# A change to a kernel

A Trainium2 kernel in raw Bass. Each change is traced through the code before it is run; then its result is given, and at the end why.

## The inputs

From the reference program:

~~~python
D_MODEL = 1024
BATCH = 1
SEQ = 512
DEPTH = 2
GRID_W = 64
CTX_LEN = 256
N_MIXERS = 3
CHUNK = 64
CONV_K = 3
Q_BLOCK = 128
ROPE_BASE = 10000.0
EPS = 1e-6
ADA_CHUNKS = 6
GDN_HEADS = 8
GDN_HEAD_K = 128
GDN_HEAD_V = 128
GDN_KW = GDN_HEADS * GDN_HEAD_K
GDN_VW = GDN_HEADS * GDN_HEAD_V
GDN_IN = 2 * GDN_KW + 2 * GDN_VW + 4 * GDN_HEADS
SSD_INNER = 2 * D_MODEL
SSD_HEAD_DIM = 64
SSD_HEADS = SSD_INNER // SSD_HEAD_DIM
SSD_GROUPS = 8
SSD_STATE = 128
SSD_GN = SSD_GROUPS * SSD_STATE
SSD_CONV_CH = SSD_INNER + 2 * SSD_GN
SSD_IN = SSD_INNER + SSD_CONV_CH + 2 * SSD_HEADS
MLA_HEADS = 16
MLA_NOPE = 64
MLA_ROPE = 32
MLA_V = 64
MLA_Q_RANK = 768
MLA_KV_RANK = 256
MLA_IN = MLA_Q_RANK + MLA_KV_RANK + MLA_ROPE
N_EXPERTS = 16
EXPERT_FF = 1024
EC_CAPACITY = 2
F32 = jnp.float32
FOX_HEADS = 8
FOX_HEAD_DIM = 64
FOX_WIDTH = FOX_HEADS * FOX_HEAD_DIM
POOL_WINDOWS = (2, 4, 8, 16)
POOL_GROUPS = len(POOL_WINDOWS)
POOL_WIDTH = D_MODEL - FOX_WIDTH
LRU_WIDTH = D_MODEL
def setup_inputs(seed=0):
    out = dict(first_inputs(seed))
    for name, value in second_inputs(seed + 1).items():
        if name != "x":
            out[name + "_2"] = value
    return out
def setup_inputs(seed=0):
    import zlib
    import numpy as np
    out = dict(_drawn_inputs(seed))
    spreads = {}
    factors = {'gdn_norm_g': 2.979,
     'ssd_conv_b': 3.357,
     'ssd_d': 3.058,
     'od_b_a_2': 58.953,
     'od_b_x_2': 25.003,
     'norm2_g': 2.932}
    for name, (base, spread) in spreads.items():
        noise = np.random.default_rng([zlib.crc32(name.encode()), seed]).standard_normal(out[name].shape)
        drawn = base * np.exp(spread * noise) if base else spread * noise
        out[name] = __import__('jax').numpy.asarray(drawn.astype(out[name].dtype))
    for name, factor in factors.items():
        out[name] = (out[name] * factor).astype(out[name].dtype)
    return out
~~~

## The kernel

This version passes the check below. Parts that the changes do not touch are left out, as marked.

~~~python
from contextlib import ExitStack, contextmanager
import numpy as np
import concourse.bass as bass
from concourse import mybir
F32 = mybir.dt.float32
U32 = mybir.dt.uint32
ALU = mybir.AluOpType
ACT = mybir.ActivationFunctionType
AX = mybir.AxisListType
P = 128
D = 1024
KT = D // P
# ... lines 13 to 15 left out
TC, TX = NC // P, NX // P
TT = TC + TX
EPS = 1e-6
SLOT = 4096
GH, GK = 8, 128
SH, SP_, SG, SN = 32, 64, 8, 128
SR = SH // SG
SI = SH * SP_
NE, FF = 16, 1024
CAPX, CAPC = 2 * NX // NE, 2 * NC // NE
CAP = CAPX + CAPC
FH, FD = 8, 64
# ... lines 28 to 32 left out
GROUP = 32
TILES = P // GROUP
ORDER = (tuple(range(TT)), tuple(reversed(range(TC))) + tuple(reversed(range(TC, TT))))
class Marks:
# ... lines 37 to 40 left out
    def at(self, step, name):
        return step * len(self.names) + self.names.index(name) + 1
class Ring:
# ... lines 44 to 50 left out
        self.slot, self.before, self.times, self.turn = [], [], [], []
        self.last, self.count, self.turns, self.wide, self.next = {}, {}, {}, 0, 0
    def plan(self, name, source, wide=False, slot=None):
        n = len(self.loads)
        if slot is None:
            slot = self.next
            self.next = (slot + 1) % self.slots
        if wide:
            if self.wide % (2 * self.slots) >= self.slots:
                slot += self.slots
            self.wide += 1
        self.index[name] = n
        self.loads.append(source if isinstance(source, tuple) else (source,))
        self.slot.append(slot)
        self.before.append(self.last.get(slot))
        self.count[slot] = self.count.get(slot, 0) + len(self.loads[n])
        self.times.append(self.count[slot])
        self.turns[slot] = self.turns.get(slot, 0) + 1
        self.turn.append(self.turns[slot])
        self.last[slot] = n
# ... lines 71 to 75 left out
    def parts(self, n):
        slot, sources = self.slot[n], self.loads[n]
        if len(sources) == 1:
            return [self.part(slot, sources[0].shape)]
        _, a, b = sources[0].shape
        whole = self.place(slot)[:, 0:len(sources) * a * b].rearrange("p (a m b) -> p a m b", m=len(sources), b=b)
        return [whole[:, :, m, :] for m in range(len(sources))]
    def view(self, name):
        n = self.index[name]
        sources = self.loads[n]
        if len(sources) == 1:
            return self.parts(n)[0]
        _, a, b = sources[0].shape
        return self.place(self.slot[n])[:, 0:len(sources) * a * b].rearrange("p (a m b) -> p a m b", m=len(sources), b=b)
    def wait(self, pe, name):
        n = self.index[name]
        pe.wait_ge(self.arrived[self.slot[n]], 16 * self.times[n])
    def done(self, engine, name):
        n = self.index[name]
        engine.wait_ge(self.used[self.slot[n]], self.turn[n])
    def used_up(self, name):
        return self.used[self.slot[self.index[name]]]
    def feed(self, sp, last):
        end = -1 if last is None else self.index[last]
        while self.issued < len(self.loads):
            n = self.issued
            before, slot = self.before[n], self.slot[n]
            if (before is not None and before > end) or (slot >= self.slots and self.extra is None):
                break
            if before is not None:
                sp.wait_ge(self.used[slot], self.turn[before])
            for target, source in zip(self.parts(n), self.loads[n]):
                sp.dma_start(target, source).then_inc(self.arrived[slot], 16)
            self.issued += 1
class Core:
    def __init__(self, nc, ctx, dram):
        self.nc, self.ctx, self.dram = nc, ctx, dram
        self.bank = [ctx.enter_context(nc.psum_tensor(f"bank{i}", [P, 512], F32)) for i in range(8)]
        self.stages, self.buffers = 0, 0
    def sb(self, ctx, name, *shape):
        self.buffers += 1
        return ctx.enter_context(self.nc.sbuf_tensor(f"{name}_b{self.buffers}", [P, *shape], F32))
# ... lines 118 to 135 left out
def constants(core):
    nc, ctx, dram = core.nc, core.ctx, core.dram
    core.ident = core.sb(ctx, "ident", P)
    core.ones = core.sb(ctx, "ones", P)
    core.tri = core.sb(ctx, "tri", 2, P)
    core.strict = core.sb(ctx, "strict", 2, P)
    core.level = core.sb(ctx, "level", len(LEVELS), P)
    core.iota = core.sb(ctx, "iota", 2 * CAPX)
    core.zero = core.sb(ctx, "zero", 1)
    core.eps = core.sb(ctx, "eps", 1)
    pieces, at = {}, 0
    for name, _ in VECTORS:
# ... lines 148 to 151 left out
    core.cols = core.sb(ctx, "cols", groups * P)
    core.col0 = {name: first for name, (first, _) in pieces.items()}
    width = {n: int(np.prod(dram[n].shape)) for n in HEADED}
    heads = core.sb(ctx, "heads", sum(width.values()))
    core.head, first = {}, 0
    for n in HEADED:
        core.head[n] = heads[:, first:first + width[n]]
        first += width[n]
    core.c2 = core.sb(ctx, "c2", KT, 2)
    copies = []
    for name, (first, n) in pieces.items():
        source, done = flat_rows(dram[name]), 0
# ... lines 164 to 168 left out
    with ExitStack() as own:
        rows = core.sb(own, "vector_rows", groups, P)
        with core.stage("rows_loaded", "rows_blank", "made", "turned", "copied") as (
# ... lines 172 to 183 left out
            def _(pool):
# ... lines 185 to 200 left out
                for n, s in enumerate(LEVELS):
                    view = core.level[:, n, :].rearrange("p (b s) -> p b s", s=2 * s)
# ... lines 203 to 206 left out
                for n, s in enumerate(LEVELS):
                    view = core.level[:, n, :].rearrange("p (b s) -> p b s", s=2 * s)
# ... lines 209 to 229 left out
            @block.scalar
            def _(act):
                act.wait_ge(copied, 1)
                for i, name in enumerate(("c", "c_ctx")):
                    first = core.col0[name]
                    act.activation(core.c2[:, :, i], core.cols[:, first:first + KT], ACT.Silu)
# ... lines 236 to 294 stand in the diff
        def _(sp):
            if last_load is not None:
                core.ring.feed(sp, last_load)
            for target, source in beside:
                sp.dma_start(target, source).then_inc(loaded, 16)
            if beside:
# ... lines 301 to 316 left out
def norm_turn(core, X, hT, tiles, factor, shift, xn, last_load):
    nt = len(tiles)
    with ExitStack() as own, core.stage("squared", "rooted", "scaled", "turned", "moved") as (
# ... lines 320 to 328 left out
        def _(act):
            for i, t in enumerate(tiles):
                last = act.activation(xn[:, i, :], X[:, i, :], ACT.Square, accum_out=ss[:, i:i + 1])
            last.then_inc(squared, 1)
# ... lines 333 to 335 left out
        def _(dve):
# ... lines 337 to 344 left out
            for k in range(KT):
                at = 0
                for run in runs:
# ... lines 348 to 350 left out
                    dve.tensor_scalar(hT[:, k, at:at + w], core.bank[n % 8][:, 0:w], factor(k, run[0]), b,
                                      ALU.mult, ALU.add).then_inc(moved, 1)
# ... lines 353 to 355 left out
        def _(pe):
            n = 0
            pe.wait_ge(scaled, 2 + nt)
            for k in range(KT):
                i = 0
                for run in runs:
                    if n >= 8:
                        pe.wait_ge(moved, n - 7)
# ... lines 364 to 372 left out
def load_x(core, X, source):
    with core.stage("loaded") as (block, loaded):
        @block.sync
        def _(sp):
            parts = input_parts(core, X) if source is None else [(X, source)]
            for target, part in parts:
                sp.dma_start(target, part).then_inc(loaded, 16)
            sp.wait_ge(loaded, 16 * len(parts))
CV = T + 2
# ... lines 382 to 399 stand in the diff
            core.ring.feed(sp, last_load)
        @block.gpsimd
        def _(pool):
            pool.memset(raw[:, :, 0:1], 0.0)
            pool.memset(raw[:, :, NC + 1:NC + 3], 0.0)
            pool.memset(raw[:, :, CV + 1:CV + 2], 0.0).then_inc(stored, 1)
        @block.tensor
        def _(pe):
            def post(n):
                _, _, _, kind, _ = jobs[n]
                if kind == "unit":
                    pe.wait_ge(squared, n + 1)
                    if n >= 2:
                        pe.wait_ge(link, 2 * (n - 1))
# ... lines 414 to 416 left out
                    last.then_inc(posted, 1)
                elif kind == "turn":
                    pe.wait_ge(activated, n + 1)
                    if n >= 2:
                        pe.wait_ge(link, 2 * (n - 1))
                    for h, (a, b) in enumerate(turn_runs):
                        for t in range(a, b):
                            last = pe.transpose(core.bank[4 + 2 * (n % 2) + h][:, (t - a) * P:(t - a + 1) * P],
                                                sl[:, n % 2, chunk_cols(t):chunk_cols(t) + P], core.ident[:])
                    last.then_inc(posted, 1)
            names = [j[0] for j in jobs]
            for n, (name, c, _, _, _) in enumerate(jobs):
                if n == 0 or names[n - 1] != name:
                    core.ring.wait(pe, name)
# ... lines 431 to 437 stand in the diff
                                         start=(k == 0), stop=(k == KT - 1))
                last.then_inc(projected, 1)
                if n == N - 1 or names[n + 1] != name:
                    pe.wait_ge(projected, n + 1)
                    pe.sem_inc(core.ring.used_up(name), 1)
                if n >= 1:
                    post(n - 1)
# ... lines 445 to 460 stand in the diff
                out = target if kind == "plain" else sl[:, n % 2, :]
                act.activation(out, cv[:, n % 2, :], ACT.Silu,
                               bias=bias(ch) if bias else 0.0).then_inc(activated, 1)
                if kind == "unit":
                    act.wait_ge(posted, n + 1)
                    if n >= 1:
                        act.wait_ge(link, 2 * n)
# ... lines 468 to 471 left out
                    last.then_inc(rooted, 1)
        @block.vector
        def _(dve):
            for n, (_, _, ch, kind, target) in enumerate(jobs):
                r, y = raw[:, n % 2, :], cv[:, n % 2, :]
                dve.wait_ge(padded, n + 1)
                if n >= 2:
                    dve.wait_ge(activated, n - 1)
                dve.tensor_scalar(y, r[:, 1:CV + 1], taps(1, ch), None, ALU.mult).then_inc(convolved, 1)
                dve.wait_ge(convolved, 3 * n + 1)
                dve.scalar_tensor_tensor(out=y, in0=r[:, 0:CV], scalar=taps(0, ch), in1=y, op0=ALU.mult,
                                         op1=ALU.add).then_inc(convolved, 1)
                dve.wait_ge(convolved, 3 * n + 2)
                dve.scalar_tensor_tensor(out=y, in0=r[:, 2:CV + 2], scalar=taps(2, ch), in1=y, op0=ALU.mult,
                                         op1=ALU.add).then_inc(convolved, 1)
                if kind == "unit":
                    goal, scale = target
                    x = sl[:, n % 2, :]
                    dve.wait_ge(activated, n + 1)
                    if n >= 1:
                        dve.wait_ge(posted, n)
                    dve.tensor_tensor(sq[:], x, x, ALU.mult).then_inc(squared, 1)
                    dve.wait_ge(rooted, n + 1)
                    dve.reciprocal(rt[:], rt[:]).then_inc(link, 1)
                    dve.wait_ge(link, 2 * n + 1)
                    dve.scalar_tensor_tensor(out=goal, in0=x, scalar=scale, in1=rt[:], op0=ALU.mult,
                                             op1=ALU.mult).then_inc(link, 1)
                elif kind == "turn":
                    dve.wait_ge(posted, n + 1)
# ... lines 501 to 506 stand in the diff
        self.lane = 32 if n <= 32 else 64
        self.tiles = P // self.lane
        self.runs = [(i * (tokens // len(banks)), (i + 1) * (tokens // len(banks))) for i in range(len(banks))]
        self.banks = [core.bank[b] for b in banks]
        self.pad = core.sb(own, "narrow_weight", KT, self.lane)
        self.pick = core.sb(own, "narrow_pick", n)
        self.parts = core.sb(own, "narrow_parts", tokens)
    def lay(self, dve, laid):
        if self.n < self.lane:
            dve.memset(self.pad[:], 0.0).then_inc(laid, 1)
        dve.tensor_reduce(self.pick[:], self.core.ident[:].rearrange("p (q i) -> p i q", i=self.lane)[:, 0:self.n, :],
                          AX.X, ALU.add).then_inc(laid, 1)
    def fill(self, dve, laid, w):
        if self.n < self.lane:
            dve.wait_ge(laid, 2)
            dve.tensor_copy(self.pad[:, :, 0:self.n], w).then_inc(laid, 1)
    def ready(self, pe, laid):
        pe.wait_ge(laid, 3 if self.n < self.lane else 1)
    def multiply(self, pe, w, hT, multiplied):
        weight = self.pad if self.n < self.lane else w
        for (a, b), bank in zip(self.runs, self.banks):
# ... lines 528 to 533 left out
        for r, ((a, b), bank) in enumerate(zip(self.runs, self.banks)):
            dve.wait_ge(multiplied, r + 1)
            dve.tensor_copy(self.parts[:, a:b], bank[:, 0:b - a]).then_inc(copied, 1)
    def turn(self, pe, acc, copied):
        for r, (a, b) in enumerate(self.runs):
            pe.wait_ge(copied, r + 1)
            for t in range(a // P, b // P):
                last = pe.matmul(acc[:, t, :], self.parts[:, t * P:(t + 1) * P], self.pick[:], start=True, stop=True)
        return last
# ... lines 543 to 551 left out
def decays(core, hT, load, H, bias, a_log, dec, with_beta, last_load):
    n = 2 * H
    first = n if with_beta else 0
# ... lines 555 to 621 left out
GQ = 4
def delta_scan(core, qT, kT, V, O, dec, h0, last_load):
# ... lines 624 to 637 left out
    with ExitStack() as own, core.stage("pe_f", "pe_b", "dve_f", "dve_b", "act_f", "act_b", "pool_f", "pool_b",
# ... lines 639 to 650 left out
        U = core.sb(own, "d_u", 2, GQ, P)
        C = core.sb(own, "d_ct", 2, GQ, TOP)
# ... lines 653 to 676 left out
        def wait(engine, marks, s, name):
            engine.wait_ge(marks.sem, marks.at(s, name))
# ... lines 679 to 798 left out
        def _(act):
            for s in steps():
                for d in (FWD, BWD):
# ... lines 802 to 806 left out
                    for h in range(GQ):
                        last = act.activation(G[:, d, h, :], B[d][0][:, h, :], ACT.Abs, scale=-1.0,
                                              bias=dec.cum[:, t, d, h0 + h:h0 + h + 1])
# ... lines 810 to 919 left out
BLOCK_PLACE = {1: (0, 0), 2: (1, 0), 6: (1, 1), 5: (2, 0), 7: (2, 1), 3: (3, 0), 4: (3, 1)}
# ... lines 921 to 924 left out
def gemm_seven(core, src, groups, tiles, evac, last_load, T, on_scalar=False):
    nt = len(tiles)
    pairs = nt // 2
    half = pairs * P
    ring = core.ring
    HN = 256
# ... lines 931 to 933 left out
    with ExitStack() as own, core.stage("token_sums", "weight_sums", "plain", "product", "combined", "first_copied",
# ... lines 935 to 937 left out
        C = core.sb(own, "product_parts", 2 if on_scalar else 1, 7, HN)
        first = core.sb(own, "first_product", 2, 1, HN)
        def tokens(i):
            _, _, _, h, at = loads[i]
            a, b = slice(0, half), slice(half, 2 * half)
            return src[:, at:at + h, a], src[:, at + h:at + 2 * h, a], src[:, at:at + h, b], src[:, at + h:at + 2 * h, b]
        def sums(i):
            _, _, _, h, at = loads[i]
            k = slice(at // 2, at // 2 + h)
            return S[:, 0, k], S[:, 1, k], tokens(i)[2], S[:, 2, k]
        def weights(i):
            _, _, load, h, _ = loads[i]
# ... lines 950 to 959 left out
        def _(pe):
            for u, (i, p) in enumerate(units):
                j, r, load, h, _ = loads[i]
# ... lines 963 to 982 left out
                for x in PRODUCT_ORDER:
# ... lines 984 to 988 left out
                    bank, side = BLOCK_PLACE[x]
# ... lines 990 to 1091 left out
def add_gated(X, gate, tmp, width=512):
    def evac(dve, linked, j, r, t, bank):
        cols = slice(j * width, (j + 1) * width)
# ... lines 1095 to 1100 left out
        target = M[:, t, j * 512:(j + 1) * 512]
# ... lines 1102 to 1105 left out
def swiglu_up(core, hT, hid, T, loads, last_load):
    HK, HN = KT // 2, NX // 2
    PRODUCTS = 7
    units = []
    for g, u, f0, tiles in loads:
        for name, part in ((g, "gate"), (u, "up")):
            units += [(name, part, f0 + c, c, c + 2 == tiles) for c in range(0, tiles, 2)]
    with ExitStack() as own, core.stage("token_sums", "weight_sums", "product", "combined", "activated", "stored",
# ... lines 1114 to 1117 left out
        C = core.sb(own, "swiglu_parts", 2, 7, HN)
        first = core.sb(own, "swiglu_first", 2, 1, HN)
# ... lines 1120 to 1268 left out
        jobs = [("ev_u", c, U[:, c, lead:]) for c in range(4)] + [("ev_q", c, QT[:, c, :]) for c in range(4)]
# ... lines 1270 to 1333 left out
    bias = core.head["ev_b_f_2"]
# ... lines 1335 to 1407 left out
            def turn(u):
                h, t = units[u]
                pe.wait_ge(normed, u + 1)
                if u >= 2:
                    pe.wait_ge(moved, u - 1)
                for j in range(t + 1):
                    last = pe.transpose(core.bank[3 + u % 2][:, j * P:(j + 1) * P], Pr[:, u % 2, j * P:(j + 1) * P],
                                        core.ident[:])
                last.then_inc(turned, 1)
# ... lines 1417 to 1496 left out
    tiles = LD // P
    taps = core.col0["od_conv_w_2"]
# ... lines 1499 to 1509 left out
        load = [f"od_in{2 + c // 4}" for c in range(KT)] + [f"od_in{c // 4}" for c in range(KT)]
# ... lines 1511 to 1634 left out
def route(core, hT, sets, layer, rows, row_parts, gates, last_load):
# ... lines 1636 to 1638 left out
    with ExitStack() as own, core.stage("summed", "dve_done", "exped", "turned", "link", "back", "laid",
# ... lines 1640 to 1683 left out
        def _(dve):
# ... lines 1685 to 1705 left out
            for tiles, cap, first, _ in sets:
                cols = slice(at, at + len(tiles) * P)
                source = affT[0:NE, cols]
                for n in range(cap // 8):
# ... lines 1710 to 1712 left out
                    if n < cap // 8 - 1:
                        target = left[0:NE, n % 2, cols]
# ... lines 1715 to 1738 left out
COLS = D // TILES
# ... lines 1740 to 1754 left out
def moe(core, layer, parts, rows, row_parts, gates, gate, last_load):
    ring = core.ring
# ... lines 1757 to 1759 left out
    target = core.x_dram.rearrange("t (c n) -> (t c) n", n=COLS)
    lanes = [slice(c * GROUP, (c + 1) * GROUP) for c in range(TILES)]
    with ExitStack() as own, core.stage("fetched_even", "fetched_odd", "tokens_turned", "tokens_moved", "activated",
# ... lines 1763 to 1771 left out
        hT = core.sb(own, "moe_hidT", groups, COLS // P, P)
        out = core.sb(own, "moe_out", 2, groups, COLS)
        og = core.sb(own, "moe_out_gate", 2, COLS)
        turn = (core.bank[4], core.bank[5])
# ... lines 1776 to 1929 left out
HG = SG // 2
def ssd_scan(core, BT, CT, XS, Y, dec, g0, last_load):
    PE_BACK, DVE_BACK = ["bturn", "state"], ["te", "fade", "state"]
    PE_FRONT, ACT_FRONT, DVE_FRONT, POOL_FRONT = ["rows", "cb"], ["gap", "decay", "rowexp"], ["cbm", "w"], ["cs", "xd"]
    with ExitStack() as own, core.stage(
# ... lines 1935 to 1957 left out
        bank = [[core.bank[4 * d + i] for i in range(4)] for d in (FWD, BWD)]
        units = [(s, g) for s in range(TT) for g in range(HG)]
        first = TC * HG
        def wait(engine, marks, u, name):
            engine.wait_ge(marks.sem, marks.at(u, name))
# ... lines 1963 to 1968 left out
        def head(x, d, t, g, r):
            at = SR * (g0 + g) + r
# ... lines 1971 to 2028 left out
        def _(act):
            for u in range(len(units)):
# ... lines 2031 to 2038 left out
                for d in (FWD, BWD):
                    t, g, _ = place(u + 1, d)
                    wait(act, pef[d], f, "rows")
                    for r in range(SR):
                        last = act.activation(G[:, d, r, :], four(bank[d][0])[:, r, :], ACT.Abs, scale=-1.0,
                                              bias=head(dec.cum, d, t, g, r))
# ... lines 2045 to 2103 left out
def vector_ops(core, ops, last_load=None):
# ... lines 2105 to 2157 left out
def head_norm(core, O, Z):
    with ExitStack() as own, core.stage("link", "rooted") as (block, link, rooted):
        sq = core.sb(own, "head_squares", TT * GH, GK)
        ss = core.sb(own, "head_sums", TT * GH)
        rows = O.rearrange("p t h c -> p (t h) c")
        @block.vector
        def _(dve):
# ... lines 2165 to 2168 left out
            dve.tensor_scalar(ss[:], ss[:], 1.0 / GK, EPS, ALU.mult, ALU.add).then_inc(link, 1)
            dve.wait_ge(rooted, 1)
            dve.reciprocal(ss[:], ss[:]).then_inc(link, 1)
            dve.wait_ge(link, 4)
            dve.tensor_tensor(rows, rows, ss[:].unsqueeze(2).to_broadcast([P, TT * GH, GK]), ALU.mult) \
                .then_inc(link, 1)
            dve.wait_ge(link, 5)
            dve.tensor_tensor(rows, rows, Z.rearrange("p t (h c) -> p (t h) c", c=GK), ALU.mult)
        @block.scalar
        def _(act):
            act.wait_ge(link, 3)
            act.activation(ss[:], ss[:], ACT.Sqrt).then_inc(rooted, 1)
def store(core, target, source):
    with core.stage("stored") as (block, stored):
        @block.sync
        def _(sp):
            sp.dma_start(target, source).then_inc(stored, 16)
            sp.wait_ge(stored, 16)
def by_k(w, a, b, r0=0, r1=None):
    r1 = w.shape[0] if r1 is None else r1
    return w[r0:r1, a:b].rearrange("(k p) n -> p k n", p=P)
def plan(core):
    ring, dram = core.ring, core.dram
    def columns_of(name, w, count, first=0, width=512):
        for j in range(count):
            a = first + j * width
            ring.plan(f"{name}{j}", by_k(w, a, min(a + width, w.shape[1])))
# ... lines 2196 to 2199 left out
    def experts(layer):
        ring.plan(f"router{layer}", by_k(dram["router_w"][layer], 0, NE))
        for e, part in expert_order():
            ring.plan(f"moe{layer}_{e}_{part}", expert_load(core, layer, e, part), wide=True)
    def swiglu(layer):
        for j in range(-(-DFF // 512)):
            for part in ("gate", "up"):
# ... lines 2207 to 2223 stand in the diff
    for half in range(2):
        columns_of(f"ssd_x{half}_", w, 2, SI + half * (SI // 2))
        ring.plan(f"ssd_b{half}", by_k(w, 2 * SI + half * 512, 2 * SI + half * 512 + 512))
        ring.plan(f"ssd_c{half}", by_k(w, 2 * SI + sn + half * 512, 2 * SI + sn + half * 512 + 512))
    columns_of("ssd_z", w, SI // 512)
    row_groups("ssd_out", dram["ssd_w_out"][0], D)
# ... lines 2230 to 2238 left out
    columns_of("ev_out", dram["ev_w_out_2"][0], 2)
    swiglu(0)
    for j in (2, 3):
        ring.plan(f"od_in{j}", by_k(dram["od_w_in_2"][0], j * 512, (j + 1) * 512))
    ring.plan("od_ax", tuple(by_k(dram[part][0].rearrange("h d e -> (h d) e"), 0, LD)
                             for part in ("od_w_a_2", "od_w_x_2")))
    for j in (0, 1):
# ... lines 2246 to 2251 stand in the diff
    hT = core.sb(own, "hT", KT, T)
    with ExitStack() as inner:
        X = core.sb(inner, "X", TT, D)
        xn = core.sb(inner, "xn", TT, D)
        load_x(core, X[:], source)
        norm_turn(core, X, hT, list(range(TT)), lambda k, t: core.factor[:, 0, k, int(t < TC)].unsqueeze(1),
                  lambda k, t: core.mod[:, k, int(t < TC)].unsqueeze(1), xn, last_load)
# ... lines 2259 to 2265 stand in the diff
            dec.beta = core.sb(scans, "gdn_beta", TT, 2, GH)
            decays(core, hT, "gdn_gates", GH, core.head["gdn_dt_bias"], core.head["gdn_a_log"], dec, True,
                   "gdn_gates")
            taps, tiles = core.col0["gdn_conv_w"], 3 * GH
            for half in range(2):
                h0 = half * GQ
                with ExitStack() as scan:
                    qT = core.sb(scan, "qT", GQ, CV)
                    kT = core.sb(scan, "kT", GQ, CV)
                    V = core.sb(scan, "V", TT, GQ, P)
                    jobs = []
                    for n, (part, kind) in enumerate((("q", "unit"), ("k", "unit"), ("v", "turn"))):
                        for h in range(GQ):
                            target = ((qT[:, h, :], GK ** -0.5), (kT[:, h, :], 1.0), V[:, :, h, :])[n]
# ... lines 2280 to 2286 stand in the diff
            gemm_seven(core, hT[:], [[(f"gdn_z{j}", KT)] for j in range(2)], range(TT),
                       lambda act, linked, j, r, t, part: act.activation(
                           Z[:, t, j * 512:(j + 1) * 512], part, ACT.Silu), "gdn_z1", block_sums(core, sums),
                       on_scalar=True)
        head_norm(core, O[:], Z[:])
        oT = hT
        runs = [range(0, TC), range(TC, TT)]
        turn_all(core, lambda k, t: O[:, t, k, :], lambda k, run: oT[:, k, run[0] * P:(run[-1] + 1) * P],
                 lambda k: columns(core, "gdn_norm_g", 0, 1), GH, runs, "gdn_z1")
        X = core.sb(own, "X", TT, D)
        gate = core.sb(own, "gate", 2, D)
        tmp = core.sb(own, "gated", 512)
        gate_rows(core, gate, 2, beside=input_parts(core, X[:]))
        gemm_seven(core, oT[:], [[(f"gdn_out{j}", KT)] for j in range(2)], range(TT),
                   add_gated(lambda t: X[:, t, :], gate, tmp), "gdn_out1", as_block_sums(Z[:]))
# ... lines 2302 to 2308 stand in the diff
            decays(core, hT, "ssd_dt", SH, core.head["ssd_dt_bias"], core.head["ssd_a_log"], dec, False, "ssd_dt")
            vector_ops(core, [lambda dve: dve.tensor_tensor(dec.to_end[:], dec.to_end[:], dec.step[:], ALU.mult)])
            taps, tiles = core.col0["ssd_conv_w"], (SI + 2 * SG * SN) // P
            for half in range(2):
                with ExitStack() as scan:
# ... lines 2314 to 2317 left out
                    jobs = [(f"ssd_x{half}_{c // 4}", c % 4, half * 8 + c, "turn", xs[:, :, c * P:(c + 1) * P])
# ... lines 2319 to 2352 left out
        X = core.sb(own, "X", TX, D)
        gate = core.sb(own, "gate", 2, D)
        tmp = core.sb(own, "gated", 512)
        gate_rows(core, gate, 2, beside=[(X[:], token_major(core.x_dram[NC:, :]))])
# ... lines 2357 to 2360 left out
def token_major(x):
    return x.rearrange("(t p) n -> p t n", p=P)
def moe_layer(core, layer, tiles):
    nt = len(tiles)
    first_row = tiles[0] * P
    sets = [(list(range(TC, TT)), CAPX, 0, NC)]
    parts = [(0, 0, CAPX)]
    if nt == TT:
        sets.insert(0, (list(range(TC)), CAPC, CAPX, 0))
        parts.append((1, CAPX, CAPC))
    before = "gdn_out1" if layer == 0 else "ssd_out1_1"
    with ExitStack() as own:
        core.ring.extra = core.sb(own, "weight_ring_extra", core.ring.slots, SLOT)
        rows = own.enter_context(core.nc.sbuf_tensor(f"slot_rows_{layer}", [P, NE], U32))
        groups = sum(cap for _, cap, _, _ in sets) // GROUP
        row_parts = own.enter_context(core.nc.sbuf_tensor(f"slot_row_parts_{layer}", [P, groups, NE], U32))
        gates = core.sb(own, "slot_gates", groups, NE)
        with ExitStack() as routing:
            hT = core.sb(routing, "hT", KT, nt * P)
            with ExitStack() as norm:
                X = core.sb(norm, "X", nt, D)
                xn = core.sb(norm, "xn", nt, D)
                load_x(core, X[:], token_major(core.x_dram[first_row:, :]))
                norm_turn(core, X, hT, tiles, lambda k, t: core.factor[:, 1, k, int(t < TC)].unsqueeze(1),
                          lambda k, t: core.mod[:, 3 * KT + k, int(t < TC)].unsqueeze(1), xn, before)
                store(core, token_major(core.h_dram[first_row:, :]), xn[:])
            route(core, hT, sets, layer, rows, row_parts, gates, f"router{layer}")
        gate = core.sb(own, "gate", 2, D)
        gate_rows(core, gate, 5, f"router{layer}")
        moe(core, layer, parts, rows, row_parts, gates, gate, f"moe{layer}_{NE - 1}_down1")
        core.ring.extra = None
# ... lines 2392 to 2394 left out
def swiglu_layer(core, X, layer, before):
    with ExitStack() as own:
        hT = core.sb(own, "hT", KT, NX)
        M = core.sb(own, "mixed", TX, D)
# ... lines 2399 to 2409 left out
def even_layer(core, X):
    with ExitStack() as own:
        hT = core.sb(own, "hT", KT, NX)
        M = core.sb(own, "mixed", TX, D)
        plain_norm(core, X, hT, M, "mix_pre_g_2", 0, f"moe1_{NE - 1}_down1")
        catT = core.sb(own, "mixedT", KT, NX)
        with ExitStack() as inner:
            QT = core.sb(inner, "qT", 4, NX)
            KTt = core.sb(inner, "kT", 4, NX)
            U = core.sb(inner, "u", len(WINDOWS), WINDOWS[-1] + NX)
            V = core.sb(inner, "v", TX, FH * FD)
# ... lines 2421 to 2428 left out
def odd_layer(core, X):
    with ExitStack() as own:
        hT = core.sb(own, "hT", KT, NX)
        M = core.sb(own, "mixed", TX, D)
# ... lines 2433 to 2442 left out
def final_norm(core, X):
    with ExitStack() as own:
# ... lines 2445 to 2447 left out
        load_x(core, gain[:], core.dram["final_norm_g"].partition_broadcast(P))
        rms_rows(core, lambda t: X[:, t, :], junk[:], inv[:], TX, D)
        vector_ops(core, [lambda dve, t=t: dve.scalar_tensor_tensor(
            out=X[:, t, :], in0=X[:, t, :], scalar=inv[:, t:t + 1], in1=gain[:], op0=ALU.mult, op1=ALU.mult)
            for t in range(TX)])
def program(nc, dram, out):
# ... lines 2454 to 2469 stand in the diff
            X = core.sb(own, "X", TX, D)
            load_x(core, X[:], token_major(core.x_dram[NC:, :]))
            final_norm(core, X)
            even_layer(core, X)
            swiglu_layer(core, X, 0, "ev_out1")
# ... lines 2475 to 2484 left out
def kernel(**inputs):
# ... lines 2486 to 2488 left out
    arrays, dram = {}, {}
    for name in INPUTS:
        a = np.ascontiguousarray(inputs[name])
        arrays[f"in_{name}"] = a
        dram[name] = nc.dram_tensor(f"in_{name}", a.shape, F32, kind="ExternalInput").ap()
# ... lines 2494 to 2497 left out
~~~

## The check

Each version is built for the chip and then run in the instruction-level simulator with its race detector on. The run must end, and the outputs must be finite and agree with the reference within bounds. A version can fail by a data race, a semaphore race, a deadlock, NaN or inf, wrong values, a read of memory that it has not written, or a refusal by the build. The simulator fills memory that was never written with NaN and refuses most reads of bytes that still belong to an earlier tile.

## Change 1, to the kernel above

~~~diff
--- before.py
+++ after.py
@@ -236,59 +236,65 @@
 def columns(core, name, index=0, count=KT):
     first = core.col0[name] + index * count
     return core.cols[:, first:first + count]
-def ada(core, layer):
-    mod = core.mod
-    tiles = 6 * D // 512
+ADA_TILES = 6 * D // 512
+ADA_FIRST = 4
+def ada_multiply(core, pe, bank, name):
+    w = core.ring.view(name)
+    for k in range(KT):
+        group = slice(GROUP * (k % TILES), GROUP * (k % TILES) + GROUP)
+        last = pe.matmul(bank[group, :], core.c32[:, k, :], w[:, k, :], start=(k < TILES), stop=(k >= KT - TILES))
+    return last
+def ada_turn(core, pe, target, rows):
+    for c in range(4):
+        last = pe.matmul(target[:, 2 * c:2 * c + 2], rows[:, c * P:(c + 1) * P], core.ada_pick[:], start=True, stop=True)
+    return last
+def ada_bias(core, layer, first, last):
+    at = core.col0["ada_b"] + 48 * layer
+    return core.cols[:, at + first:at + last].unsqueeze(2).to_broadcast([P, last - first, 2])
+def ada_factor(core, dve, layer, n):
+    norm, chunk = (("norm1_g", 1), ("norm2_g", 4))[n]
+    g = columns(core, norm, layer).unsqueeze(2).to_broadcast([P, KT, 2])
+    return dve.scalar_tensor_tensor(out=core.factors[layer][:, n, :, :],
+                                    in0=core.mods[layer][:, chunk * KT:(chunk + 1) * KT, :], scalar=1.0, in1=g,
+                                    op0=ALU.add, op1=ALU.mult)
+def ada(core):
+    mod = core.mods[0]
     with ExitStack() as own, core.stage("moved", "m", "turned", "laid") as (block, moved, m, turned, laid):
-        rows = core.sb(own, "ada_rows", 6 * D)
-        c32 = core.sb(own, "c_padded", KT, GROUP)
-        pick = core.sb(own, "ada_pick", 2)
+        rows = core.sb(own, "ada_rows", ADA_FIRST, 512)
         @block.sync
         def _(sp):
-            core.ring.feed(sp, f"ada{layer}_{tiles - 1}")
+            core.ring.feed(sp, f"ada0_{ADA_FIRST - 1}")
         @block.tensor
         def _(pe):
             def turn(j):
                 pe.wait_ge(moved, j + 1)
-                for c in range(4 * j, 4 * j + 4):
-                    last = pe.matmul(core.bank[7][:, 2 * c:2 * c + 2], rows[:, c * P:(c + 1) * P], pick[:],
-                                     start=True, stop=True)
-                if j == tiles - 1:
+                last = ada_turn(core, pe, core.bank[7][:, 8 * j:8 * j + 8], rows[:, j, :])
+                if j == ADA_FIRST - 1:
                     last.then_inc(turned, 1)
             pe.wait_ge(laid, 3)
-            for j in range(tiles):
-                name = f"ada{layer}_{j}"
+            for j in range(ADA_FIRST):
+                name = f"ada0_{j}"
                 core.ring.wait(pe, name)
-                w = core.ring.view(name)
-                if j >= 4:
-                    pe.wait_ge(moved, j - 3)
-                for k in range(KT):
-                    group = slice(GROUP * (k % 4), GROUP * (k % 4) + GROUP)
-                    last = pe.matmul(core.bank[j % 4][group, :], c32[:, k, :], w[:, k, :],
-                                     start=(k < 4), stop=(k >= 4))
-                last.then_inc(core.ring.used_up(name), 1)
+                ada_multiply(core, pe, core.bank[j], name).then_inc(core.ring.used_up(name), 1)
                 if j >= 1:
                     turn(j - 1)
-            turn(tiles - 1)
+            turn(ADA_FIRST - 1)
         @block.vector
         def _(dve):
-            dve.memset(c32[:], 0.0).then_inc(laid, 1)
+            dve.memset(core.c32[:], 0.0).then_inc(laid, 1)
             dve.wait_ge(laid, 1)
-            dve.tensor_copy(c32[:, :, 0:2], core.c2[:]).then_inc(laid, 1)
-            dve.tensor_reduce(pick[:], core.ident[:].rearrange("p (q i) -> p i q", i=GROUP)[:, 0:2, :], AX.X,
+            dve.tensor_copy(core.c32[:, :, 0:2], core.c2[:]).then_inc(laid, 1)
+            dve.tensor_reduce(core.ada_pick[:], core.ident[:].rearrange("p (q i) -> p i q", i=GROUP)[:, 0:2, :], AX.X,
                               ALU.add).then_inc(laid, 1)
-            for j in range(tiles):
-                core.ring.done(dve, f"ada{layer}_{j}")
-                dve.tensor_copy(rows[:, j * 512:(j + 1) * 512], core.bank[j % 4][:]).then_inc(moved, 1)
+            for j in range(ADA_FIRST):
+                core.ring.done(dve, f"ada0_{j}")
+                dve.tensor_copy(rows[:, j, :], core.bank[j][:]).then_inc(moved, 1)
             dve.wait_ge(turned, 1)
-            bias = core.cols[:, core.col0["ada_b"] + 48 * layer:core.col0["ada_b"] + 48 * layer + 48]
-            dve.tensor_tensor(mod[:], core.bank[7][:, 0:96].rearrange("p (c i) -> p c i", i=2),
-                              bias.unsqueeze(2).to_broadcast([P, 48, 2]), ALU.add).then_inc(m, 1)
+            n = 4 * ADA_FIRST
+            dve.tensor_tensor(mod[:, 0:n, :], core.bank[7][:, 0:2 * n].rearrange("p (c i) -> p c i", i=2),
+                              ada_bias(core, 0, 0, n), ALU.add).then_inc(m, 1)
             dve.wait_ge(m, 1)
-            for n, (norm, chunk) in enumerate((("norm1_g", 1), ("norm2_g", 4))):
-                g = columns(core, norm, layer).unsqueeze(2).to_broadcast([P, KT, 2])
-                dve.scalar_tensor_tensor(out=core.factor[:, n, :, :], in0=mod[:, chunk * KT:(chunk + 1) * KT, :],
-                                         scalar=1.0, in1=g, op0=ALU.add, op1=ALU.mult)
+            ada_factor(core, dve, 0, 0)
 def gate_rows(core, gate, chunk, last_load=None, beside=()):
     with core.stage("spread", "loaded") as (block, spread, loaded):
         @block.sync
@@ -382,18 +388,22 @@
 SEQ0 = NC + 2
 def chunk_cols(t):
     return t * P + (0 if t < TC else 2)
-def conv_project(core, hT, jobs, taps, bias, last_load):
+def conv_project(core, hT, jobs, taps, bias, last_load, side=(), complete=False):
     nc = core.nc
     with ExitStack() as own, core.stage("projected", "padded", "convolved", "activated", "squared",
-                                        "posted", "rooted", "link", "stored") as (
-            block, projected, padded, convolved, activated, squared, posted, rooted, link, stored):
+                                        "posted", "rooted", "link", "stored", "side_done", "side_copied",
+                                        "side_turned", "side_added") as (
+            block, projected, padded, convolved, activated, squared, posted, rooted, link, stored, side_done,
+            side_copied, side_turned, side_added):
         raw = core.sb(own, "conv_in", 2, CV + 2)
         cv = core.sb(own, "conv_out", 2, CV)
         sl = core.sb(own, "conv_silu", 2, CV)
         sq = core.sb(own, "conv_square", CV)
         rt = core.sb(own, "conv_root", CV)
+        side_rows = core.sb(own, "side_rows", 2, 512) if side else None
         half = T // 2
         N = len(jobs)
+        SIDE = slice(half, half + 8)
         turn_runs = ((0, 4), (4, TT))
         @block.sync
         def _(sp):
@@ -431,7 +441,16 @@
                 w = core.ring.view(name)
                 if n >= 2:
                     pe.wait_ge(padded, n - 1)
-                for h in range(2):
+                if 1 <= n <= len(side):
+                    pe.wait_ge(side_copied, n)
+                    ada_turn(core, pe, core.bank[2 * (n % 2) + 1][:, SIDE], side_rows[:, (n - 1) % 2, :])
+                if n < len(side):
+                    load = "ada{}_{}".format(*side[n])
+                    core.ring.wait(pe, load)
+                    ada_multiply(core, pe, core.bank[2 * (n % 2)], load).then_inc(side_done, 1)
+                for h in ((1, 0) if n < len(side) else (0, 1)):
+                    if h == 0 and n < len(side):
+                        pe.wait_ge(side_copied, n + 1)
                     acc = core.bank[2 * (n % 2) + h][:, 0:half]
                     for k in range(KT):
                         last = pe.matmul(acc, w[:, k, c * P:(c + 1) * P], hT[:, k, h * half:(h + 1) * half],
@@ -445,16 +464,27 @@
             post(N - 1)
         @block.scalar
         def _(act):
+            def copy_side(n):
+                if n < len(side):
+                    act.wait_ge(side_done, n + 1)
+                    act.sem_inc(core.ring.used_up("ada{}_{}".format(*side[n])), 1)
+                    act.activation(side_rows[:, n % 2, :], core.bank[2 * (n % 2)][:], ACT.Copy).then_inc(side_copied, 1)
             act.wait_ge(stored, 1)
+            copy_side(0)
             for n, (_, _, ch, kind, target) in enumerate(jobs):
                 act.wait_ge(projected, n + 1)
                 if n >= 2:
                     act.wait_ge(convolved, 3 * (n - 1))
                 a, b = core.bank[2 * (n % 2)], core.bank[2 * (n % 2) + 1]
                 r = raw[:, n % 2, :]
+                if 1 <= n <= len(side):
+                    layer, j = side[n - 1]
+                    act.activation(core.mods[layer][:, 4 * j:4 * j + 4, :].rearrange("p c i -> p (c i)"), b[:, SIDE],
+                                   ACT.Copy).then_inc(side_turned, 1)
                 act.activation(r[:, 1:1 + NC], a[:, 0:NC], ACT.Copy)
                 act.activation(r[:, SEQ0 + 1:SEQ0 + 1 + half - NC], a[:, NC:half], ACT.Copy)
                 act.activation(r[:, SEQ0 + 1 + half - NC:CV + 1], b[:, 0:half], ACT.Copy).then_inc(padded, 1)
+                copy_side(n + 1)
                 act.wait_ge(convolved, 3 * (n + 1))
                 if n >= 2 and kind != "plain":
                     act.wait_ge(link, 2 * (n - 1))
@@ -501,6 +531,17 @@
                     for h, (a, b) in enumerate(turn_runs):
                         view = core.bank[4 + 2 * (n % 2) + h][:, 0:(b - a) * P]
                         dve.tensor_copy(target[:, a:b, :], view.rearrange("p (t c) -> p t c", c=P)).then_inc(link, 1)
+            if complete:
+                dve.wait_ge(side_turned, len(side))
+                n = 4 * ADA_FIRST
+                dve.tensor_tensor(core.mods[0][:, n:48, :], core.mods[0][:, n:48, :], ada_bias(core, 0, n, 48),
+                                  ALU.add).then_inc(side_added, 1)
+                dve.tensor_tensor(core.mods[1][:], core.mods[1][:], ada_bias(core, 1, 0, 48),
+                                  ALU.add).then_inc(side_added, 1)
+                dve.wait_ge(side_added, 2)
+                ada_factor(core, dve, 0, 1)
+                ada_factor(core, dve, 1, 0)
+                ada_factor(core, dve, 1, 1)
 class Narrow:
     def __init__(self, core, own, n, tokens, banks):
         self.core, self.n = core, n
@@ -2207,17 +2248,21 @@
                 w = dram[f"ffn_w_{part}_2"][layer]
                 ring.plan(f"ffn{layer}_{part}{j}", by_k(w, j * 512, min((j + 1) * 512, DFF)))
         row_groups(f"ffn{layer}_down", dram["ffn_w_down_2"][layer], D)
-    columns_of("ada0_", dram["ada_w"][0], 12)
+    columns_of("ada0_", dram["ada_w"][0], ADA_FIRST)
     w = dram["gdn_w_in"][0]
     gdn = GH * GK
     ring.plan("gdn_gates", by_k(w, 4 * gdn, 4 * gdn + 4 * GH))
+    def side(half, tiles):
+        for layer, j in SIDE_TILES[half][tiles]:
+            ring.plan(f"ada{layer}_{j}", by_k(dram["ada_w"][layer], j * 512, (j + 1) * 512), slot=2)
     for half in range(2):
-        for n, part in enumerate("qkv"):
-            ring.plan(f"gdn_{part}{half}", by_k(w, n * gdn + half * 512, n * gdn + half * 512 + 512))
+        for n, (part, tiles) in enumerate((("q", slice(0, 1)), ("k", slice(1, 5)), ("v", slice(5, None)))):
+            ring.plan(f"gdn_{part}{half}", by_k(w, n * gdn + half * 512, n * gdn + half * 512 + 512),
+                      slot=(n + half) % 2)
+            side(half, tiles)
     columns_of("gdn_z", w, 2, 3 * gdn)
     columns_of("gdn_out", dram["gdn_w_out"][0], 2)
     experts(0)
-    columns_of("ada1_", dram["ada_w"][1], 12)
     w = dram["ssd_w_in"][0]
     sn = SG * SN
     ring.plan("ssd_dt", by_k(w, 2 * SI + 2 * sn, 2 * SI + 2 * sn + 2 * SH))
@@ -2246,6 +2291,8 @@
         ring.plan(f"od_in{j}", by_k(dram["od_w_in_2"][0], j * 512, (j + 1) * 512))
     columns_of("od_out", dram["od_w_out_2"][0], 2)
     swiglu(1)
+SIDE_ALL = [(0, j) for j in range(ADA_FIRST, ADA_TILES)] + [(1, j) for j in range(ADA_TILES)]
+SIDE_TILES = (SIDE_ALL[0:10], SIDE_ALL[10:20])
 def tile_cols(t, first=0):
     return slice((t - first) * P, (t - first + 1) * P)
 def first_norm(core, own, source, last_load):
@@ -2259,7 +2306,7 @@
     return hT
 def gdn_layer(core):
     with ExitStack() as own:
-        hT = first_norm(core, own, None, "ada0_11")
+        hT = first_norm(core, own, None, f"ada0_{ADA_FIRST - 1}")
         O = core.sb(own, "gdn_o", TT, GH, GK)
         with ExitStack() as scans:
             dec = Decays(core, scans, "gdn", GH)
@@ -2280,7 +2327,7 @@
                             jobs.append((f"gdn_{part}{half}", h, n * GH + h0 + h, kind, target))
                     conv_project(core, hT, jobs,
                                  lambda w, ch: core.cols[:, taps + w * tiles + ch:taps + w * tiles + ch + 1],
-                                 None, f"gdn_v{half}")
+                                 None, f"gdn_v{half}", SIDE_TILES[half], half == 1)
                     delta_scan(core, qT, kT, V, O[:, :, h0:h0 + GQ, :], dec, h0, f"gdn_v{half}")
         Z = core.sb(own, "gdn_z", TT, D)
         with ExitStack() as sums:
@@ -2302,7 +2349,7 @@
         store(core, token_major(core.x_dram), X[:])
 def ssd_layer(core):
     with ExitStack() as own:
-        hT = first_norm(core, own, token_major(core.x_dram), "ada1_11")
+        hT = first_norm(core, own, token_major(core.x_dram), f"moe0_{NE - 1}_down1")
         Y = core.sb(own, "ssd_y", TX, SH, SP_)
         with ExitStack() as scans:
             dec = Decays(core, scans, "ssd", SH)
@@ -2454,16 +2501,22 @@
     with ExitStack() as ctx:
         core = Core(nc, ctx, dram)
         core.ring = Ring(nc, ctx, 3)
-        core.mod = core.sb(ctx, "mod", 48, 2)
-        core.factor = core.sb(ctx, "factor", 2, KT, 2)
         core.x_dram = nc.dram_tensor("residual", (T, D), F32, kind="Internal").ap()
         core.h_dram = nc.dram_tensor("normed", (T, D), F32, kind="Internal").ap()
         plan(core)
         constants(core)
-        ada(core, 0)
-        gdn_layer(core)
-        moe_layer(core, 0, list(range(TT)))
-        ada(core, 1)
+        second = (core.sb(ctx, "mod", 48, 2), core.sb(ctx, "factor", 2, KT, 2))
+        with ExitStack() as first_layer:
+            core.mods = (core.sb(first_layer, "mod", 48, 2), second[0])
+            core.factors = (core.sb(first_layer, "factor", 2, KT, 2), second[1])
+            core.mod, core.factor = core.mods[0], core.factors[0]
+            with ExitStack() as conditioning:
+                core.c32 = core.sb(conditioning, "c_padded", KT, GROUP)
+                core.ada_pick = core.sb(conditioning, "ada_pick", 2)
+                ada(core)
+                gdn_layer(core)
+            moe_layer(core, 0, list(range(TT)))
+        core.mod, core.factor = second
         ssd_layer(core)
         with ExitStack() as own:
             moe_layer(core, 1, list(range(TC, TT)))
~~~

### Trace

Step 1. The hunks in order.
- `ada` now handles only layer 0, tiles 0..3, in banks 0..3 and 7. Helpers `ada_multiply`, `ada_turn`, `ada_bias`, `ada_factor` are added, and `core.c32` and `core.ada_pick` become shared.
- `conv_project` gains `side`, `complete`, four semaphores, `side_rows` (4096 bytes per partition) and `SIDE` = columns 384:392.
- PE gains a side product in bank `2*(n%2)` and a side turn in bank `2*(n%2)+1`. It runs h=1 before h=0 while side tiles remain.
- ACT gains `copy_side` and the copy of the turned columns into `core.mods`.
- DVE gains the `complete` tail.
- `plan` has four ada0 loads, q/k/v in slots 0 and 1, and side tiles in slot 2. `ada1_` leaves its old place.
- `SIDE_TILES` holds two lists of ten.
- `first_norm` gets new last loads, the conv call gets `SIDE_TILES[half], half == 1`, and `program` allocates two mods and two factors.

Step 2. `ada`. `pe.wait_ge(laid, 3)` covers the memset, copy and reduce. For j = 0..3 the bank is j, each written once, so the removed `moved` wait guarded a reuse that no longer exists. DVE copies bank j after `core.ring.done`, whose increment sits on the last matmul of the product. The turn waits `moved, j + 1`, writes bank 7 columns 8j:8j+8, and `turned` rides on the last one. DVE reads 0:32 after it. mod chunks 0..15 cover shift (0..7) and scale (8..15), which is what `ada_factor(core, dve, 0, 0)` needs, and `m` orders it. This block closes.

Step 3. Side product against PSUM. At n=0 the product fills all 512 columns of bank 0 in four partition groups; `start` for k<4 touches each 32-partition quadrant once, and k=4..7 accumulate. ACT waits `side_done` 1 and copies. PE meanwhile runs h=1 in bank 1, then waits `side_copied, n + 1` before h=0 overwrites bank 0. At n=2 bank 0 is taken again after `padded` ≥ 1, which follows ACT's reads of job 0. No conflict there.

Step 4. Do the turned columns survive? At n=1 `ada_turn` writes bank 3 columns 384:392, then h=1 writes 0:384 with start. By the Trainium skill's PSUM page, a first matmul clears the bits of the bank, not the bytes, so columns 384:392 keep their data. ACT reads them after `projected` ≥ 2, before `padded` is raised. The values stand.

Step 5. `side_rows` reuse. Tile n+1 is copied after `side_done` ≥ n+2. That product follows the turn of tile n in PE order, and the turn of tile n-1, which read the same half of `side_rows`, came an iteration earlier. Matmuls complete in program order, so the write cannot overtake the read.

Step 6. Cross waits of PE and ACT. PE at job n, h=0 needs `copy_side(n)`, issued by ACT in iteration n-1 before its `posted, n` wait. PE's `post(n-1)`, which supplies that, comes after the job n matmuls. For n=1: ACT iteration 0 pads, copies side 1, PE finishes job 1, posts 0, and ACT proceeds. No cycle arises between these two.

Step 7. Now the loads. `columns_of("ada0_", ..., 4)` gives indices 0..3 in slots 0,1,2,0, and `gdn_gates` is index 4, slot 1. With side tiles named t0..t9, half 0 plans:
- q0: index 5, slot 0, before 3.
- t0: index 6, slot 2, before 2.
- k0: index 7, slot 1, before 4.
- t1..t4: indices 8..11, slot 2, before 6, 8, 9, 10.
- v0: index 12, slot 0, before 5.
- t5: index 13, slot 2, before 11.
- t6: index 14, slot 2, before 13.
- t7..t9: indices 15..17.

t0..t7 are ada0_4..ada0_11, and t8, t9 are ada1_0, ada1_1.

Step 8. Which are issued? Earlier feeds: with last ada0_3, end=3, the loop passes gates, q0 and t0 and stops at k0 (before 4). With last `gdn_gates`, end=4, k0 passes and t1 (before 6) stops it. `conv_project` then calls `core.ring.feed(sp, last_load)` with `gdn_v0`, so end=12:
- t1 waits the use of t0, then t2, t3, t4 follow likewise.
- v0 waits the use of q0, raised when job 3 is projected.
- t5 has before 11 ≤ 12 and is issued.
- t6 has before 13 > 12, so `(before is not None and before > end)` holds and the loop breaks.

The break is decided while building, so no later use of t5 can restart it.

Step 9. Who needs t6? `conv_project` receives all ten tiles of `SIDE_TILES[0]`, with 12 jobs. For n=6, `n < len(side)` is 6 < 10, and PE executes `core.ring.wait(pe, "ada0_10")`. Slot 2 counts ada0_2 as 1, t0 as 2, t5 as 7 and t6 as 8, so the wait is `arrived[2]` ≥ 128. Only 7 loads have been sent: the value stays at 112. PE stops before job 6 is projected, ACT stops in `copy_side(6)` on `side_done` ≥ 7, and DVE waits for `padded` ≥ 7.

Step 10. Could SP run on and send t6 from a later stage? The next stage, `delta_scan`, also has last `gdn_v0` and the same end. The first feed reaching t6 is that of half 1 with `gdn_v1`. The stage body and Block exit are left out, but `norm_turn`'s ACT reads `X[:, i, :]` with no wait at its head, after `load_x` made only SP wait for the DMA. Stages therefore have to be joined at their ends. SP cannot leave this block until PE does, and PE cannot leave without t6.

Step 11. Remaining places. The `complete` tail waits for ten `side_turned`, raised at n=1..10; before half 1, mods columns from half 0 are already written. `ada_bias(core, 0, 16, 48)` has 32 columns, matching 48-16. DVE's in-place adds precede the factors through `side_added` ≥ 2. Half 1 has the same feed fault at its seventh tile. The increments of `used[2]` for the ada tiles come from PE in `ada` and from ACT later, in different stages. `side_rows` and `c_padded` add about 5 KiB; the total cannot be formed from the lines printed.

Step 12. Weighing. The PSUM and `side_rows` sharing is ordered; the feed limit is not adapted to side tiles planned after v. The stall at job 6 of the first `conv_project` holds on every schedule and comes before any output. The one lesser doubt is the unseen stage exit. The forecast is a hang with PE waiting for `ada0_10`.

Verdict before the run: it deadlocks (chance of passing: 4 in 100).

### Result

The version deadlocked.

~~~text
DeadlockException: Deadlock detected!
simulate(): machine quiescent with 40 timeline(s) still parked — deadlock:
  Core 0: PE waits for SP, SP waits for PL, PL waits for ACT, ACT waits for PE.
  Core 0: PE is stuck at I-816 (Matmult, kernel.py:245): weights_arrived_2 (Sem102) is 112 and must be >= 128. SP I-5054 (DMACopy, kernel.py:108) would add 16, but comes 9 i
~~~

## Trying a fix

Step 9 found this wait: `weights_arrived_2` 112 of 128 is t6, `ada0_10`. `feed` must reach `SIDE_TILES[half][-1]` in both halves. Planning v after all side tiles would instead stall job 8, where PE waits for v before t8's product. The message is cut after "9 i".

~~~diff
--- before.py
+++ after.py
@@ -2328,5 +2328,5 @@
                     conv_project(core, hT, jobs,
                                  lambda w, ch: core.cols[:, taps + w * tiles + ch:taps + w * tiles + ch + 1],
-                                 None, f"gdn_v{half}", SIDE_TILES[half], half == 1)
+                                 None, "ada{}_{}".format(*SIDE_TILES[half][-1]), SIDE_TILES[half], half == 1)
                     delta_scan(core, qT, kT, V, O[:, :, h0:h0 + GQ, :], dec, h0, f"gdn_v{half}")
         Z = core.sb(own, "gdn_z", TT, D)
~~~

In half 0 the end becomes 17, so t6 to t9 pass, then q1, t10 and k1, whose predecessors k0, t9 and v0 are all used inside the same block. In half 1 the loads run on to gdn_out0 and stop at gdn_out1. Semaphore counts and buffers stay unchanged. The remaining risk is a fault in the half 1 tail or later stages that the hang hid, but the traced values and orders there close. Chance of passing: 88 in 100.

The patched version passed the check.

The run confirms that the raised bound removes the stall and that no second fault shows in the simulator; the patched version was not run on a chip. The patch cures the fault in both halves and gives up no part of the change. `delta_scan` keeps `gdn_v{half}`, which needs no mending, since the feed in `conv_project` has already issued past that bound. The remark on planning v last was not run.

## Why change 1 failed

`feed` issues a load only if its predecessor in the slot, where it has one, lies at or before the bound, and it breaks at the first load that fails this. So a stage's bound must cover the predecessor of every load up to the last one it consumes that no earlier stage has issued. This follows from the printed code. Before the change `gdn_v{half}` was itself the last load that `conv_project` consumed. A chip would hang too (not run): the Trainium skill's page on debugging hangs lists unsatisfiable semaphore waits as a cause.

The trace in hindsight. The forecast was right, by the real cause. Steps 7 to 9 decided it.

One detail in step 9 is false: "DVE waits for `padded` ≥ 7". ACT in iteration 5 raises `padded` to 6, then stalls in `copy_side(6)`, before the activation of job 5. Job 5 is a `unit` job, so DVE stops earlier, at `dve.wait_ge(activated, n + 1)`, for 6.

Step 10 inferred the block exit from left-out lines; the message's chain of waits is consistent with it. Step 11's second fault, at the seventh tile of half 1, recounts as `before` 26 > 25, and the patched version does not have it. The pass also agrees with steps 3 to 6: the simulator finds nothing against the orderings they claim.

To carry over. When loads are added to a prefetch plan behind the load that bounds a stage's feed, check the predecessor in its slot of each load not yet issued, up to the last one the stage consumes, against that bound, and compare the arrivals issued with the last wait in the stage.
